# A change to a kernel

A Trainium2 kernel in raw Bass. Each change is traced through the code before it is run; then its result is given, and at the end why.

## The inputs

From the reference program:

~~~python
D_MODEL = 1024
BATCH = 1
SEQ = 256
DEPTH = 2
N_META = 16
D_MIX = D_MODEL
POOL_WIDTH = D_MIX // 4
POOL_WINDOWS = (2, 4, 8, 16)
POOL_GROUP = POOL_WIDTH // len(POOL_WINDOWS)
CONV_WIDTH = D_MIX // 4
CONV_K = 3
GLA_WIDTH = D_MIX // 2
GLA_HEADS = 4
GLA_DV = GLA_WIDTH // GLA_HEADS
GLA_DK = GLA_DV // 2
GLA_KW = GLA_HEADS * GLA_DK
GLA_GATE_RANK = 16
GLA_TAU = 16.0
GLA_CHUNK = 64
D_FF = 2816
FFN_RESID = 0.5
EPS = 1e-6
PROJ_SIZES = (POOL_WIDTH, CONV_WIDTH, CONV_WIDTH, CONV_WIDTH, GLA_KW, GLA_KW, GLA_WIDTH, GLA_GATE_RANK, GLA_WIDTH)
D_PROJ = sum(PROJ_SIZES)
kernel_name = 'hymba_pool_conv_gla_macaron_block'
_drawn_inputs = setup_inputs
def setup_inputs(seed: int = 0) -> dict:
    key = jax.random.key(seed)
    ks = jax.random.split(key, 22)
    f32 = jnp.float32
    nrm = lambda k, shape, s: jax.random.normal(k, shape, f32) * s
    gain = lambda k, shape: 1.0 + 0.02 * jax.random.normal(k, shape, f32)
    return {
        'x': nrm(ks[0], (BATCH, SEQ, D_MODEL), 1.0),
        'meta': nrm(ks[1], (N_META, D_MODEL), 1.0),
        'ffn1_pre': gain(ks[2], (DEPTH, D_MODEL)),
        'ffn1_post': gain(ks[3], (DEPTH, D_MODEL)),
        'ffn1_wg': nrm(ks[4], (DEPTH, D_MODEL, D_FF), D_MODEL ** -0.5),
        'ffn1_wu': nrm(ks[5], (DEPTH, D_MODEL, D_FF), D_MODEL ** -0.5),
        'ffn1_wd': nrm(ks[6], (DEPTH, D_FF, D_MODEL), D_FF ** -0.5),
        'mix_pre': gain(ks[7], (DEPTH, D_MODEL)),
        'mix_post': gain(ks[8], (DEPTH, D_MODEL)),
        'w_in': nrm(ks[9], (DEPTH, D_MODEL, D_PROJ), D_MODEL ** -0.5),
        'pool_w': nrm(ks[10], (DEPTH, len(POOL_WINDOWS), POOL_GROUP, POOL_GROUP), POOL_GROUP ** -0.5),
        'pool_scale': gain(ks[11], (DEPTH, POOL_WIDTH)),
        'conv_w': nrm(ks[12], (DEPTH, CONV_K, CONV_WIDTH), CONV_K ** -0.5),
        'gla_w2': nrm(ks[13], (DEPTH, GLA_GATE_RANK, GLA_KW), GLA_GATE_RANK ** -0.5),
        'gla_b2': nrm(ks[14], (DEPTH, GLA_KW), 0.01),
        'gla_norm': gain(ks[15], (DEPTH, GLA_WIDTH)),
        'w_out': nrm(ks[16], (DEPTH, D_MIX, D_MODEL), D_MIX ** -0.5),
        'ffn2_pre': gain(ks[17], (DEPTH, D_MODEL)),
        'ffn2_post': gain(ks[18], (DEPTH, D_MODEL)),
        'ffn2_wg': nrm(ks[19], (DEPTH, D_MODEL, D_FF), D_MODEL ** -0.5),
        'ffn2_wu': nrm(ks[20], (DEPTH, D_MODEL, D_FF), D_MODEL ** -0.5),
        'ffn2_wd': nrm(ks[21], (DEPTH, D_FF, D_MODEL), D_FF ** -0.5),
    }
def setup_inputs(seed=0):
    import zlib
    import numpy as np
    out = dict(_drawn_inputs(seed))
    spreads = {}
    factors = {'ffn1_post': 3.232,
     'mix_post': 2.691,
     'pool_scale': 12.181,
     'gla_b2': 8.0,
     'gla_norm': 13.593,
     'ffn2_pre': 4.072,
     'ffn2_post': 16.417}
    for name, (base, spread) in spreads.items():
        noise = np.random.default_rng([zlib.crc32(name.encode()), seed]).standard_normal(out[name].shape)
        drawn = base * np.exp(spread * noise) if base else spread * noise
        out[name] = __import__('jax').numpy.asarray(drawn.astype(out[name].dtype))
    for name, factor in factors.items():
        out[name] = (out[name] * factor).astype(out[name].dtype)
    return out
~~~

## The kernel

This version passes the check below. Parts that the changes do not touch are left out, as marked.

~~~python
from contextlib import ExitStack
import numpy as np
import concourse.bass as bass
from concourse import mybir
ALU = mybir.AluOpType
ACT = mybir.ActivationFunctionType
F32 = mybir.dt.float32
F32R = mybir.dt.float32r
I32 = mybir.dt.int32
U32 = mybir.dt.uint32
P = 128
NMETA = 16
D = 1024
KT = D // P
FF = 2816
FT = FF // P
GROUPS = FT // 2
HEADS = 4
EPS = 1e-6
RING = 4
UNIT = 2048
DOWN_K = (6, 6, 5, 5)
LOG_DECAY_MIN = -50.0
MIX_UNITS = 14
TAU = 16.0
WARM_START, WARM_BOUNDARY = 6, 3
C_QK = 1024
C_GLOW = 2048
PROJ = (("v0", 1536), ("v1", 1792), ("pool", 0), ("cb", 256), ("cc", 512), ("cu", 768), ("g0", 2064), ("g1", 2320))
OUT = {name: n + 1 for n, name in enumerate(("q", "k", "pool", "cb", "cc", "cu", "g0", "g1"))}
EVACS = len(OUT)
POOL_WINDOWS = (2, 4, 8, 16)
BASE = 4
LEVELS = (8, 16, 32)
MASKED = 1 + len(LEVELS)
TAILED = 3
JOBS = MASKED + 4
# ... lines 38 to 51 left out
def trunk(nc, x, meta, ffn1_pre, ffn1_post, ffn1_wg, ffn1_wu, ffn1_wd, mix_pre, mix_post, w_in,
          pool_w, pool_scale, conv_w, gla_w2, gla_b2, gla_norm, w_out,
          ffn2_pre, ffn2_post, ffn2_wg, ffn2_wu, ffn2_wd, consts, out):
    SEQ = x.shape[1]
    T = SEQ + NMETA
    DEPTH = w_in.shape[0]
    TAIL = T - 2 * P
    FFN_UNITS = 2 * GROUPS + 4 * len(DOWN_K)
    phases = []
    u0 = 0
    for layer in range(DEPTH):
        for kind in ("ffn1", "mix", "ffn2"):
# ... lines 64 to 71 left out
    NB = len(phases)
    def weights(ph):
        wg, wu, wd = (ffn1_wg, ffn1_wu, ffn1_wd) if ph["kind"] == "ffn1" else (ffn2_wg, ffn2_wu, ffn2_wd)
        tiled = lambda w: w[ph["layer"]].rearrange("(k p) n -> p k n", p=P)
        return tiled(wg), tiled(wu), tiled(wd)
    ctx = ExitStack()
    with ctx:
        def sb(name, shape, dt=F32):
            return ctx.enter_context(nc.sbuf_tensor(name, shape, dt))
        def sem(name):
            return ctx.enter_context(nc.semaphore(name))
# ... lines 83 to 102 left out
        sq_odd = sb("sq_odd", [P, 2, T])
        mean4 = sb("mean4", [P, T // 4])
        root4 = sb("root4", [P, T // 4])
        def mask(n, rows, cols):
            at = P + 2 * T + n * 32
            return cst[0:rows, at:at + cols].bitcast(U32)
        ffn_floats = 2 * FT * T + 8 * T
        PAD = 16
# ... lines 111 to 115 left out
        def place(name, shape, dt=F32):
            n = 4 * int(np.prod(shape[1:]))
            t = nc.alloc_sbuf_tensor_at(name, shape, dt, offset=arena_at + laid[0])
            laid[0] += n
            assert laid[0] <= arena_bytes, (name, laid[0], arena_bytes)
            return t
# ... lines 122 to 136 left out
        lt = place("lt", [P, 2, T])
        dec = place("dec", [P, 2, 2, T])
        qd = place("qd", [P, 2, 2, T])
        kd = place("kd", [P, 2, 2, T])
# ... lines 141 to 147 left out
        yq_lo = place("yq_lo", [P, 4, T], F32R)
        mid = place("mid", [P, 2, T // BASE])
        z_pad = place("z_pad", [P, 2, 2 + T])
        glow = z_pad[0:NMETA, 0, 2:2 + T]
        y_tmp = sq_odd
        inv_dec = lt
        c_b = lt
        y_head = v
        o_sq2 = kd
        sq_even = dec[:, 0]
        f_flat = f[:, :, :].rearrange("p k t -> p (k t)")
        n_win = 2 * (PAD + T)
        pool_in, win_a, win_b = (f_flat[:, i * n_win:(i + 1) * n_win].rearrange("p (a t) -> p a t", a=2)
                                 for i in range(3))
        ps = ctx.enter_context(nc.psum_tensor("ps", [P, 8, 512], F32))
        raw_in = [sem(f"raw_in{i}") for i in range(RING)]
        unit_hi = sem("unit_hi")
        unit_lo = sem("unit_lo")
        unit_used = sem("unit_used")
# ... lines 167 to 176 left out
        ones_set = sem("ones_set")
# ... lines 178 to 182 left out
        xl_ready = sem("xl_ready")
        sq_ready = sem("sq_ready")
        ss_pre = sem("ss_pre")
        pre_root = sem("pre_root")
        pre_inv = sem("pre_inv")
# ... lines 188 to 194 left out
        gate_ready = sem("gate_ready")
        silu_done = sem("silu_done")
        up_evac = sem("up_evac")
        hid_mul = sem("hid_mul")
        hid_hi_ready = sem("hid_hi_ready")
        hid_lo_ready = sem("hid_lo_ready")
        pair_out = sem("pair_out")
        sq_pair = sem("sq_pair")
        sq_used = sem("sq_used")
        ss_post = sem("ss_post")
        done_out = sem("done_out")
        m_evac = sem("m_evac")
        m_cleared = sem("m_cleared")
        half_done = sem("half_done")
        tile_done = sem("tile_done")
        z_mm = sem("z_mm")
        z_out = sem("z_out")
        lt_step = sem("lt_step")
        dec_arg = sem("dec_arg")
# ... lines 214 to 244 left out
        C = {}
# ... lines 246 to 254 left out
        def col(name, layer, i):
            base, per = C[name]
            c = base + layer * per + i
            return par[:, c:c + 1]
        def load_rows(eng, name, src, per, landed):
            r0 = C[name][0]
            if name == "conv_w":
                by_tile = src.rearrange("l j (a p) -> (l j a) p", p=P)
            else:
                by_tile = src.rearrange("l (a p) -> (l a) p", p=P)
            eng.dma_start(par_rows[r0:r0 + DEPTH * per, :], by_tile).then_inc(landed, 16)
        def f32(ap):
            return ap.bitcast(F32)
        def quarters(x_, t0):
            return x_[:, t0:T].rearrange("p (j t) -> p j t", j=4)
        def squares(blk, pair):
            if phases[blk]["kind"] == "mix":
                return sq_odd if pair % 2 else sq_even
            return sq_all[:, 2 * pair:2 * pair + 2]
        def spread(ph_t0, n):
            w = (T - ph_t0) // 4
            src = ps[:, 4:8, 0:w]
            return src if n == 1 else src.unsqueeze(1).to_broadcast([P, n, 4, w])
        def last_of(ph, what):
            return ph["u0"] + what + 1 + RING
        UP_UNITS = 2 * GROUPS
        def job_bank(j):
            return 4 + 2 * (j % 2)
        @block.sync
        def _(sp):
            def load(slot, value, *copies):
                sp.wait_ge(unit_lo, value)
                for dst, src in copies:
                    sp.dma_start(dst, src).then_inc(raw_in[slot], 16)
            def first_unit():
                wg, wu, _ = weights(phases[0])
                dst = raw[:, 0].rearrange("p (s k n) -> p s k n", s=2, k=4)
                sp.dma_start(meta_tok[:, :], meta).then_inc(x_in[0], 16)
                for half in range(2):
                    cols, ks = slice(half * 512, half * 512 + 512), slice(2 * half, 2 * half + 2)
                    for tt in range(2):
                        sp.dma_start(x_tok[:, tt, cols], x[0, tt * P:(tt + 1) * P, cols]).then_inc(x_in[half], 16)
                    if half:
                        sp.dma_start(dst[:, 0, ks], wg[:, ks, 0:256]).then_inc(raw_in[0], 16)
                    sp.dma_start(dst[:, 1, ks], wu[:, ks, 0:256]).then_inc(raw_in[0] if half else first_in, 16)
            def other_rows():
                for name, src, per in rows[1:]:
                    load_rows(sp, name, src, per, par_in)
            def constant_loads():
                sp.dma_start(cst[:, P:], consts[:, P:]).then_inc(masks_in, 16)
                sp.dma_start(w2[:, :, :], gla_w2.rearrange("l r n -> r l n")).then_inc(mix_in, 16)
                for l in range(DEPTH):
                    sp.dma_start(w_glow[:, l * KT:(l + 1) * KT, :],
                                 w_in[l].rearrange("(k p) n -> p k n", p=P)[:, :, C_GLOW:C_GLOW + NMETA])\
                      .then_inc(glow_in, 16)
                sp.wait_ge(zeroed, 1)
                for g in range(2):
                    sp.dma_start(wp[g * 64:g * 64 + 64, :, :, g * 64:g * 64 + 64].rearrange("c l a d -> c (l a) d"),
                                 pool_w.rearrange("l (a g) c d -> g c (l a) d", g=2)[g]).then_inc(mix_in, 16)
# ... lines 314 to 317 left out
                    def up_unit(j, value, cols):
                        slot = (u0 + j) % RING
                        dst = raw[:, slot].rearrange("p (s k n) -> p s k n", s=2, k=4)
                        ks = slice(4 * (j % 2), 4 * (j % 2) + 4)
                        load(slot, value, (dst[:, 0], wg[:, ks, cols]), (dst[:, 1], wu[:, ks, cols]))
# ... lines 323 to 345 left out
                    def block_unit(j, w, k0, nk, c0, n):
                        slot = (u0 + j) % RING
                        dst = raw[:, slot, 0:nk * n].rearrange("p (k n) -> p k n", k=nk)
                        half = nk // 2
                        load(slot, u0 + j + 1, (dst[:, 0:half], w[:, k0:k0 + half, c0:c0 + n]),
                             (dst[:, half:nk], w[:, k0 + half:k0 + nk, c0:c0 + n]))
# ... lines 352 to 363 left out
        def _(act):
            dummies = iter(range(tables.shape[1]))
            def load_table(function):
                n = next(dummies)
                act.activation(tables[:, n:n + 1], ones[:, 0:1], function)
            act.dma_start(cst[:, 0:P], consts[:, 0:P]).then_inc(ident_in, 16)
            load_rows(act, *rows[0], gain_in)
            act.dma_start(raw[:, 0, 0:512].rearrange("p (k n) -> p k n", k=2), weights(phases[0])[0][:, 0:2, 0:256])\
               .then_inc(first_in, 16)
            act.wait_ge(ones_set, 1)
            load_table(ACT.Copy)
            def high(slot, n, arrived, free):
                act.wait_ge(raw_in[slot], arrived)
                act.wait_ge(unit_used, free)
                act.activation(w_hi[:, slot, 0:n], raw[:, slot, 0:n], ACT.Copy).then_inc(unit_hi, 1)
            def high_unit(u, n):
                high(u % RING, n, 32 * (u // RING + 1), u + 1)
            def split_h(bnd, gain, layer, t0):
                for kk in range(KT):
                    act.wait_ge(h_ready, 8 * bnd + kk + 1)
                    act.activation(x_hi[:, kk, t0:T], h[:, kk, t0:T], ACT.Copy,
                                   scale=col(gain, layer, kk)).then_inc(xh_ready, 1)
                    act.activation(f[:, kk, t0:T], h[:, kk, t0:T], ACT.Square).then_inc(sq_ready, 1)
            def pair_evac(blk, pair, bank, t0, sem_, count):
                src = ps[:, bank:bank + 2, 0:T - t0]
                mix = phases[blk]["kind"] == "mix"
                if pair < 3:
                    act.wait_ge(sem_, count)
                    if pair == 2 and mix:
                        act.wait_ge(sq_used, 2 * phases[blk]["m"] + 1)
                    dst = squares(blk, pair)
                    act.activation(dst[:, :, t0:T], src, ACT.Square).then_inc(sq_pair, 1)
                    act.activation(f[:, 2 * pair:2 * pair + 2, t0:T], src, ACT.Copy).then_inc(pair_out, 1)
                else:
                    if mix:
                        act.wait_ge(sq_used, 2 * phases[blk]["m"] + 2)
                    dst = squares(blk, 3)
                    act.wait_ge(tile_done, blk + 1)
                    act.activation(dst[:, 0, t0:T], src[:, 0], ACT.Square).then_inc(sq_pair, 1)
                    act.wait_ge(sem_, count)
                    act.activation(dst[:, 1, t0:T], src[:, 1], ACT.Square).then_inc(sq_pair, 1)
            def high_x(kk):
                act.wait_ge(h_ready, kk + 1)
                act.activation(x_hi[:, kk, :], h[:, kk, :], ACT.Copy, scale=col("ffn1_pre", 0, kk)).then_inc(xh_ready, 1)
            def first_high(half):
                tiles = lambda w: w[:, 0].rearrange("p (s n) -> p s n", s=2)[:, :, 512 * half:512 * half + 512]
                if half:
                    act.wait_ge(raw_in[0], 32)
                else:
                    act.wait_ge(first_in, 32)
                act.activation(tiles(w_hi), tiles(raw), ACT.Copy).then_inc(unit_hi if half else first_hi, 1)
# ... lines 415 to 422 left out
            for kk in range(KT):
                act.activation(f[:, kk, :], h[:, kk, :], ACT.Square).then_inc(sq_ready, 1)
            act.wait_ge(eps_set, 1)
            load_table(ACT.Sqrt)
            for ph in phases:
# ... lines 428 to 432 left out
                w4 = (T - t0) // 4
                act.wait_ge(ss_pre, bnd + 1)
                act.activation(mean4[:, 0:w4], ps[:, 4, 0:w4], ACT.Sqrt, bias=eps[:, :],
                               scale=1.0 / D).then_inc(pre_root, 1)
# ... lines 437 to 439 left out
                if ph["kind"] != "mix":
                    fi = ph["f"]
                    def group(parity, ua, i4, i32, idx, dst, first=False):
                        high(ua % RING, UNIT, i32 + 32 * (ua // RING + 1), i4 + (ua + 1))
                        if first:
                            load_table(ACT.Silu)
                        act.wait_ge(gate_ready, idx)
                        act.activation(gate[:, parity, :, t0:T], gate[:, parity, :, t0:T], ACT.Silu)\
                           .then_inc(silu_done, 1)
                        high((ua + 1) % RING, UNIT, i32 + 32 * ((ua + 1) // RING + 1), i4 + (ua + 2))
                        act.wait_ge(hid_mul, idx)
                        act.activation(dst, up[:, parity, :, t0:T], ACT.Copy).then_inc(hid_hi_ready, 1)
# ... lines 452 to 468 left out
                else:
                    m, t1 = ph["m"], ph["t_out"]
                    def ahead(j):
                        high_unit(u0 + j, UNIT)
                    def decays(j):
                        act.wait_ge(dec_arg, JOBS * m + j + 1)
                        n = T if j < TAILED or j == JOBS - 1 else 2 * P
                        if j == 0:
                            act.activation(inv_dec[:, :, :], dec[:, 0], ACT.Exp, scale=-1.0 / TAU).then_inc(inv_exp, 1)
                            act.wait_ge(inv_exp, m + 1)
                        act.activation(dec[:, j % 2, :, 0:n], dec[:, j % 2, :, 0:n], ACT.Exp, scale=1.0 / TAU)\
                           .then_inc(dec_exp, 1)
# ... lines 481 to 545 left out
                    def high_y(dst, src, **kw):
                        act.activation(dst, src, ACT.Copy, **kw).then_inc(y_hi, 1)
# ... lines 548 to 557 left out
                    for p_ in range(2):
                        act.wait_ge(o_mm, 2 * m + p_ + 1)
                        act.activation(o_sq2[:, p_], ps[:, 4 + 2 * p_:6 + 2 * p_, 0:T], ACT.Square).then_inc(o_sq, 1)
                    act.wait_ge(o_sum, m + 1)
                    act.activation(la[:, 0, :], ps[:, 3, 0:T], ACT.Sqrt, bias=eps[:, :], scale=1.0 / P)\
# ... lines 563 to 592 left out
        def _(v_):
            own = [0]
            def mark(ins):
                ins.then_inc(dve, 1)
                own[0] += 1
                return own[0]
            def low(slot, n, count):
                v_.wait_ge(unit_hi, count)
                v_.tensor_tensor(w_lo[:, slot, 0:n], raw[:, slot, 0:n], f32(w_hi[:, slot, 0:n]), ALU.subtract)\
                  .then_inc(unit_lo, 1)
            def low_unit(u, n):
                low(u % RING, n, u + 1)
            def tok(r, a, t0):
                return r[:, t0:T].unsqueeze(1).to_broadcast([P, a, T - t0])
            def new_h(bnd, post, pre, layer, layer_pre, t0, final):
                def low_x(kk):
                    v_.wait_ge(xh_ready, 8 * bnd + kk + 1)
                    v_.scalar_tensor_tensor(x_lo[:, kk, t0:T], h[:, kk, t0:T], col(pre, layer_pre, kk),
                                            f32(x_hi[:, kk, t0:T]), ALU.mult, ALU.subtract).then_inc(xl_ready, 1)
                c = {}
                def scale(kk, n):
                    v_.wait_ge(pair_out, 4 * (bnd - 1) + kk // 2 + 1)
                    fq = f[:, kk, t0:T].rearrange("p (j t) -> p j t", j=4) if n == 1 else \
                        f[:, kk:kk + 2, t0:T].rearrange("p k (j t) -> p k j t", j=4)
                    c[kk] = c[kk + n - 1] = mark(v_.tensor_tensor(fq, fq, spread(t0, n), ALU.mult))
                def add(kk):
                    v_.wait_ge(dve, c[kk])
                    v_.scalar_tensor_tensor(h[:, kk, t0:T], f[:, kk, t0:T], col(post, layer, kk),
                                            h[:, kk, t0:T], ALU.mult, ALU.add).then_inc(h_ready, 1)
                v_.wait_ge(post_bc, bnd)
                for kk in range(KT):
# ... lines 624 to 628 left out
                if not final:
# ... lines 630 to 632 left out
                    if phases[bnd]["kind"] == "mix":
                        v_.wait_ge(pre_inv, bnd + 1)
                        v_.wait_ge(glow_mm, phases[bnd]["m"] + 1)
                        w4 = T // 4
                        for j in range(4):
# ... lines 638 to 641 left out
            def invert(root, count, done, t0):
                w4 = (T - t0) // 4
                v_.wait_ge(root, count)
                v_.reciprocal(root4[:, 0:w4], mean4[:, 0:w4]).then_inc(done, 1)
            def other_parameters():
                v_.wait_ge(ends_tr, 1 + KT + 1)
                c = mark(v_.tensor_copy(par[:, n_first:n_rows], ps[:, 6, T + n_first:T + n_rows]))
                v_.wait_ge(dve, c)
                for name in ("ffn1_post", "ffn2_post"):
                    cs = slice(C[name][0], C[name][0] + DEPTH * KT)
                    last = v_.tensor_scalar(par[:, cs], par[:, cs], 0.5, None, ALU.mult)
                c = mark(last)
                v_.wait_ge(dve, c)
                v_.sem_inc(par_ready, 1)
# ... lines 656 to 661 left out
            def first_low(half):
                tiles = lambda w: w[:, 0].rearrange("p (s n) -> p s n", s=2)[:, :, 512 * half:512 * half + 512]
                if half:
                    v_.wait_ge(unit_hi, 1)
                else:
                    v_.wait_ge(first_hi, 1)
                v_.tensor_tensor(tiles(w_lo), tiles(raw), f32(tiles(w_hi)), ALU.subtract)\
                  .then_inc(unit_lo if half else first_lo, 1)
            v_.wait_ge(ends_tr, 1)
            v_.tensor_copy(par[:, 0:n_first], ps[:, 7, T:T + n_first]).then_inc(par_ready, 1)
            def low_x(kk):
                v_.wait_ge(xh_ready, kk + 1)
                v_.scalar_tensor_tensor(x_lo[:, kk, :], h[:, kk, :], col("ffn1_pre", 0, kk),
                                        f32(x_hi[:, kk, :]), ALU.mult, ALU.subtract).then_inc(xl_ready, 1)
# ... lines 676 to 689 left out
            POST = {"ffn1": "ffn1_post", "mix": "mix_post", "ffn2": "ffn2_post"}
            PRE = {"ffn1": "ffn1_pre", "mix": "mix_pre", "ffn2": "ffn2_pre"}
            for ph in phases:
                u0, layer, bnd, t0 = ph["u0"], ph["layer"], ph["b"], ph["t_in"]
                low_unit(u0 + 3, UNIT)
                if ph["kind"] != "mix":
                    fi = ph["f"]
                    def group(parity, ua, i4, idx, first=False):
                        low(ua % RING, UNIT, i4 + (ua + 1))
                        if first:
                            v_.wait_ge(r_pre_out, bnd + 1)
                        v_.wait_ge(unit_used, i4 + (ua + 2))
                        v_.wait_ge(hid_lo_ready, idx)
                        bank = 4 * parity
                        v_.tensor_tensor(gate[:, parity, :, t0:T], ps[:, bank:bank + 2, 0:T - t0],
                                         tok(r_pre, 2, t0), ALU.mult).then_inc(gate_ready, 1)
                        v_.tensor_tensor(up[:, parity, :, t0:T], ps[:, bank + 2:bank + 4, 0:T - t0],
                                         tok(r_pre, 2, t0), ALU.mult).then_inc(up_evac, 1)
                        low((ua + 1) % RING, UNIT, i4 + (ua + 2))
# ... lines 709 to 730 left out
                    def ahead(j):
                        low_unit(u0 + j, UNIT)
                    def by_block(x_, bs, n):
                        return x_[:, :, 0:n].rearrange("p a (n s) -> p a n s", s=bs)
# ... lines 735 to 760 left out
                    def keys_of(j):
                        if j == 0:
                            return lambda x_: x_[:, :, :]
                        if j == JOBS - 1:
                            return (lambda x_: x_[:, :, 0:2 * P])
                        bs = 2 * BASE << (j - 1)
                        n, hf = (T if T % bs == 0 else 2 * P), bs // 2
                        return (lambda x_: by_block(x_, bs, n)[:, :, :, 0:hf])
                    def k_decay(j):
                        v_.wait_ge(dec_exp, JOBS * m + j + 1)
                        if j >= 2:
                            v_.wait_ge(job_mm, JOBS * m + j - 1)
                        keys = keys_of(j)
                        d = dec[:, j % 2] if j else inv_dec
                        v_.tensor_tensor(keys(kd[:, j % 2]), keys(k), keys(d), ALU.mult).then_inc(k_dec, 1)
# ... lines 776 to 789 left out
                    def low_y(n, kk, src):
                        v_.wait_ge(y_hi, 8 * m + n)
                        hi, lo = (yq_hi, yq_lo) if kk < 4 else (x_hi, x_lo)
                        v_.tensor_tensor(lo[:, kk, :], src, f32(hi[:, kk, :]), ALU.subtract).then_inc(y_lo, 1)
                    def out_of_psum(name, dst, bank, used, by=r_pre):
                        v_.wait_ge(unit_used, last_of(ph, used))
                        v_.tensor_tensor(dst, ps[:, bank:bank + 2, 0:T], tok(by, 2, 0), ALU.mult).then_inc(m_evac, 1)
# ... lines 797 to 871 left out
                    def gated(a):
                        v_.wait_ge(g_silu, 2 * m + a // 2 + 1)
                        return v_.scalar_tensor_tensor(y_head[:, a, :], ps[:, 4 + a, 0:T], col("gla_norm", layer, a),
                                                       g_out[:, a, :], ALU.mult, ALU.mult)
# ... lines 876 to 889 left out
                for n in range(2):
                    v_.wait_ge(sq_pair, 5 * bnd + 4 + n)
                    last = v_.tensor_copy(f[:, 6 + n, t_end:T], ps[:, 6 + n, 0:T - t_end])
                last.then_inc(pair_out, 1)
                invert(post_root, bnd + 1, post_inv, t_end)
                final = bnd == NB - 1
                nx = phases[min(bnd + 1, NB - 1)]
                new_h(bnd + 1, POST[ph["kind"]], PRE[nx["kind"]], layer, nx["layer"], t_end, final)
            v_.wait_ge(ends_tr, 2 + KT + 4)
            v_.tensor_copy(out_tok[:, 1, 512:1024], ps[:, 3, :]).then_inc(staged[3], 1)
        @block.gpsimd
        def _(pool):
            pool.memset(wp[:, :, :, :], 0.0).then_inc(zeroed, 1)
            pool.sem_inc(hid_lo_ready, 1)
            pool.sem_inc(hid_lo_ready, 1)
            for ph in phases:
                bnd, t0 = ph["b"], ph["t_in"]
                if ph["kind"] != "mix":
                    fi = ph["f"]
                    def group(parity, idx, dst_hi, dst_lo):
                        pool.wait_ge(silu_done, idx)
                        pool.wait_ge(up_evac, idx + 2)
                        pool.tensor_tensor(up[:, parity, :, t0:T], gate[:, parity, :, t0:T],
                                           up[:, parity, :, t0:T], ALU.mult).then_inc(hid_mul, 1)
                        pool.wait_ge(hid_hi_ready, idx)
                        pool.tensor_tensor(dst_lo, up[:, parity, :, t0:T], f32(dst_hi), ALU.subtract)\
                            .then_inc(hid_lo_ready, 1)
                    group(0, GROUPS * fi + 1, hid_hi[:, 0:2, t0:T], hid_lo[:, 0:2, t0:T])
                    with pool.Fori(0, GROUPS // 2) as i:
                        for g in (1, 2):
                            tiles = bass.ds(i * 4 + 2 * g, 2)
                            group(g % 2, i * 2 + (GROUPS * fi + g + 1), hid_hi[:, tiles, t0:T], hid_lo[:, tiles, t0:T])
                else:
                    m = ph["m"]
                    pool.wait_ge(ss_pre, bnd + 1)
                    pool.memset(s_c[:, :, :, :], 0.0)
                    pool.memset(s_last[:, :, :, :], 0.0)
                    pool.memset(s_all.rearrange("p c h t -> p (c h) t")[:, :, 0:P], 0.0)
                    pool.memset(z_pad[:, :, 0:2], 0.0)
                    pool.memset(qd[:, 1], 0.0)
                    pool.memset(kd[:, 1], 0.0)
                    for w in (pool_in, win_a, win_b):
# ... lines 932 to 934 left out
                    def q_decay(j):
                        pool.wait_ge(dec_exp, JOBS * m + j + 1)
                        if j >= 2:
                            pool.wait_ge(job_mm, JOBS * m + j - 1)
                        if j == 0:
                            queries = lambda x_: x_[:, :, :]
                        elif j == JOBS - 1:
                            queries = lambda x_: x_[:, :, 2 * P:T]
                        else:
                            bs = 2 * BASE << (j - 1)
                            n = T if T % bs == 0 else 2 * P
                            by = lambda x_: x_[:, :, 0:n].rearrange("p a (n s) -> p a n s", s=bs)
                            queries = lambda x_: by(x_)[:, :, :, bs // 2:bs]
                        pool.tensor_tensor(queries(qd[:, j % 2]), queries(q), queries(dec[:, j % 2]), ALU.mult)\
                            .then_inc(q_dec, 1)
                    pool.wait_ge(masks_in, 16)
                    pool.wait_ge(m_evac, EVACS * m + OUT["q"])
                    step = [8 * m]
                    def own(ins):
                        ins.then_inc(pool_own, 1)
                        step[0] += 1
                        pool.wait_ge(pool_own, step[0])
                    now = slice(PAD, PAD + T)
                    back = lambda n: slice(PAD - n, PAD - n + T)
                    lo_, hi_ = slice(0, 64), slice(64, P)
                    for j in range(3):
                        q_decay(j)
                    pool.wait_ge(m_evac, EVACS * m + OUT["pool"])
                    own(pool.tensor_tensor(win_a[:, :, now], pool_in[:, :, now], pool_in[:, :, back(1)], ALU.add))
                    own(pool.tensor_tensor(win_b[:, :, now], win_a[:, :, now], win_a[:, :, back(2)], ALU.add))
                    q_decay(3)
                    own(pool.tensor_tensor(y_tmp[lo_, 0, :], win_a[lo_, 0, now], inv_count[lo_, 0], ALU.mult))
                    own(pool.tensor_tensor(y_tmp[hi_, 0, :], win_b[hi_, 0, now], inv_count[hi_, 0], ALU.mult))
                    own(pool.tensor_tensor(win_a[:, 1, now], win_b[:, 1, now], win_b[:, 1, back(4)], ALU.add))
                    q_decay(4)
                    own(pool.tensor_tensor(y_tmp[lo_, 1, :], win_a[lo_, 1, now], inv_count[lo_, 1], ALU.mult))
                    own(pool.tensor_tensor(win_b[hi_, 1, now], win_a[hi_, 1, now], win_a[hi_, 1, back(8)], ALU.add))
                    own(pool.tensor_tensor(y_tmp[hi_, 1, :], win_b[hi_, 1, now], inv_count[hi_, 1], ALU.mult))
                    pool.tensor_tensor(y_tmp[:, :, :], y_tmp[:, :, :], pool_in[:, :, now], ALU.subtract)\
                        .then_inc(pool_win, 1)
                    assert step[0] == 8 * (m + 1)
                    for j in range(5, JOBS):
                        q_decay(j)
        @block.tensor
        def _(pe):
            def mm3(out_, wh, wl, xh, xl, first, last):
                pe.matmul(out_, wh, xh, start=first, stop=False)
                pe.matmul(out_, wh, xl, start=False, stop=False)
                return pe.matmul(out_, wl, xh, start=False, stop=last)
            def unit(slot, count, view, k_list, m_list, bank, xs, t0, k_first, k_last, high=None, low=None,
                     m_sets=None, after=None, before_last=None, at=-1, between=None):
                pe.wait_ge(unit_lo, count)
                xh, xl = xs
                m_sets = m_sets or [m_list]
                def low_part(kk, kg, ms_):
                    pe.wait_ge(*low(kg))
                    for mm in ms_:
                        last = pe.matmul(ps[:, bank + mm, 0:T - t0], view(w_hi, kk, mm), xl[:, kg, t0:T],
                                         start=False, stop=kg == k_last)
                    return last
                for n, ms_ in enumerate(m_sets):
                    for kk, kg in enumerate(k_list):
                        if before_last and n == len(m_sets) - 1 and kk == at % len(k_list):
                            before_last()
                        outs = [ps[:, bank + mm, 0:T - t0] for mm in ms_]
                        if high:
                            pe.wait_ge(*high(kg))
                        for o, mm in zip(outs, ms_):
                            if not high:
                                last = mm3(o, view(w_hi, kk, mm), view(w_lo, kk, mm), xh[:, kg, t0:T], xl[:, kg, t0:T],
                                           kg == k_first, kg == k_last)
                            else:
                                pe.matmul(o, view(w_hi, kk, mm), xh[:, kg, t0:T], start=kg == k_first, stop=False)
                                pe.matmul(o, view(w_lo, kk, mm), xh[:, kg, t0:T], start=False, stop=False)
                        if high and kk:
                            low_part(kk - 1, kg - 1, ms_)
                    if high:
                        last = low_part(kk, kg, ms_)
                    if after and n < len(m_sets) - 1 and after[n] is not None:
                        last.then_inc(after[n], 1)
                    if between and n == 0:
                        between()
                last.then_inc(unit_used, 1)
            def up_view(slot):
                def view(w, kk, mm):
                    tiles = w[:, slot].rearrange("p (s k n) -> p s k n", s=2, k=4)
                    return tiles[:, mm // 2, kk, (mm % 2) * P:(mm % 2 + 1) * P]
                return view
            def k_view(slot, nk, n):
                def view(w, kk, mm):
                    return w[:, slot, 0:nk * n].rearrange("p (k n) -> p k n", k=nk)[:, kk, mm * P:(mm + 1) * P]
                return view
            def add_tile(bank, src, t0, first, last):
                w4 = (T - t0) // 4
                for j in range(4):
                    ins = pe.matmul(ps[32 * j:32 * j + 32, bank, 0:w4], ones[:, 0:32],
                                    src[:, t0 + j * w4:t0 + (j + 1) * w4], start=first, stop=last)
                return ins
            def spread_roots(t0, done):
                w4 = (T - t0) // 4
                for j in range(4):
                    ins = pe.matmul(ps[:, 4 + j, 0:w4], ones[32 * j:32 * j + 1, 0:P], root4[32 * j:32 * j + 1, 0:w4],
                                    start=True, stop=True)
                ins.then_inc(done, 1)
            def sum_pair(blk, t0, pair):
                pe.wait_ge(sq_pair, 5 * blk + pair + 1)
                mix = phases[blk]["kind"] == "mix"
                if pair == 0 and mix:
                    pe.wait_ge(pair_out, 4 * blk + 2)
                for n in range(2):
                    last = add_tile(3, squares(blk, pair)[:, n], t0, pair == 0 and n == 0, False)
                if pair < 2 and mix:
                    last.then_inc(sq_used, 1)
            def sum_tile(blk, t0, n):
                pe.wait_ge(sq_pair, 5 * blk + 4 + n)
                last = add_tile(3, squares(blk, 3)[:, n], t0, False, n == 1)
                if n == 1:
                    last.then_inc(ss_post, 1)
            def opening(ph, view_of, t0):
                u0, bnd = ph["u0"], ph["b"]
                def spread_pre():
                    pe.wait_ge(pre_inv, bnd + 1)
                    if ph["kind"] == "mix":
                        pe.wait_ge(glow_out, ph["m"] + 1)
                    spread_roots(t0, pre_bc)
                def decay_gate():
                    pe.wait_ge(r_pre_out, bnd + 1)
                    pe.wait_ge(mix_in, 48)
                    for a in range(2):
                        last = pe.matmul(ps[:, 4 + a, 0:T], w2[:, ph["layer"], a * P:(a + 1) * P], glow, start=True,
                                         stop=True)
                    last.then_inc(z_mm, 1)
                def with_low(j):
# ... lines 1068 to 1079 left out
                for j in range(2):
# ... lines 1081 to 1084 left out
                    for kk in range(4):
                        kg = 4 * j + kk
                        if bnd == 0 and kg == 0:
                            pe.wait_ge(first_lo, 1)
                        if bnd == 0 and kg == 2:
                            pe.wait_ge(unit_lo, 1 + RING)
                        pe.wait_ge(xh_ready, 8 * bnd + kg + 1)
                        for mm in range(4):
                            o = ps[:, mm, 0:T - t0]
                            pe.matmul(o, view(w_hi, kk, mm), x_hi[:, kg, t0:T], start=kg == 0, stop=False)
                            pe.matmul(o, view(w_lo, kk, mm), x_hi[:, kg, t0:T], start=False, stop=False)
                    if bnd == 0 and j == 0:
                        with_low(0)
                if bnd == 0:
                    pe.wait_ge(par_in, 16 * (len(rows) - 1))
                    pe.wait_ge(h_ready, KT)
                    pe.transpose(ps[:, 6, T:T + n_rows], par_rows[0:n_rows, :], ident[0:n_rows, 0:n_rows])\
                      .then_inc(ends_tr, 1)
                pe.wait_ge(sq_ready, 8 * bnd + 8)
                for kk in range(KT):
                    last = add_tile(4, f[:, kk], t0, kk == 0, kk == KT - 1)
                last.then_inc(ss_pre, 1)
                if ph["kind"] == "mix":
                    pe.wait_ge(glow_ready, 1)
                    w4 = T // 4
                    for kk in range(KT):
                        for j in range(4):
                            last = pe.matmul(ps[32 * j:32 * j + NMETA, 5, 0:w4], w_glow[:, ph["layer"] * KT + kk, :],
                                             h[:, kk, j * w4:(j + 1) * w4], start=kk == 0, stop=kk == KT - 1)
                    last.then_inc(glow_mm, 1)
                if bnd:
                    with_low(0)
                    if ph["kind"] != "mix":
                        spread_pre()
                    with_low(1)
# ... lines 1120 to 1122 left out
            def stay_warm(bank, products):
                for _ in range(products):
                    pe.matmul(ps[:, bank, 0:T], ones[:, 0:P], ones[:, :], start=True, stop=True)
            for _ in range(RING):
                pe.sem_inc(unit_used, 1)
            pe.wait_ge(ones_set, 1)
            stay_warm(0, WARM_START)
# ... lines 1130 to 1146 left out
            for ph in phases:
                u0, layer, bnd, t0 = ph["u0"], ph["layer"], ph["b"], ph["t_in"]
                xs = (x_hi, x_lo)
                if ph["kind"] != "mix":
                    fi = ph["f"]
                    def group(parity, ja, i4, idx):
                        pe.wait_ge(up_evac, idx)
                        for j in range(2):
                            u = u0 + ja + j
                            unit(u % RING, i4 + (u + 1 + RING), up_view(u % RING), range(4 * j, 4 * j + 4), range(4),
                                 4 * parity, xs, t0, 0, KT - 1)
# ... lines 1158 to 1168 left out
                    def hid_tile(kg):
                        return (hid_lo_ready, GROUPS * fi + kg // 2 + 1 + 2)
                    for pair in range(KT // 2):
                        if pair >= 2:
                            pe.wait_ge(pair_out, 4 * bnd + pair - 1)
                        k0 = 0
                        for j, nk in enumerate(DOWN_K):
                            u = d0 + 4 * pair + j
                            kw = {}
                            if pair == 0:
                                kw = dict(high=hid_tile, low=hid_tile)
                            if pair == 3 and j == 3:
                                def all_sums():
                                    for p_ in range(3):
                                        sum_pair(bnd, t0, p_)
                                    sum_tile(bnd, t0, 0)
                                kw = dict(m_sets=[[0], [1]], after=[tile_done], before_last=all_sums)
                            unit(u % RING, u + 1 + RING, k_view(u % RING, nk, 256), range(k0, k0 + nk), range(2),
                                 4 + 2 * (pair % 2), hid, t0, 0, FT - 1, **kw)
                            k0 += nk
                    sum_tile(bnd, t0, 1)
                    t_end = t0
                else:
                    m, t1 = ph["m"], ph["t_out"]
                    t_end = t1
                    names = [n_ for n_, _ in PROJ]
                    def part(name, bank, k0, k1):
                        u = u0 + 2 + names.index(name)
                        view = k_view(u % RING, 8, 256)
                        if k0 == 0:
                            pe.wait_ge(unit_lo, u + 1 + RING)
                        for kk in range(k0, k1):
                            for mm in range(2):
                                last = mm3(ps[:, bank + mm, 0:T], view(w_hi, kk, mm), view(w_lo, kk, mm), x_hi[:, kk, :],
                                           x_lo[:, kk, :], kk == 0, kk == KT - 1)
                        if k1 == KT:
                            last.then_inc(unit_used, 1)
                    def wait_out(name):
                        pe.wait_ge(m_evac, EVACS * m + OUT[name])
                    def taken(n):
                        pe.wait_ge(cp_out, MASKED * m + n)
                    def act_has(n):
                        pe.wait_ge(act_out, 5 * m + n)
# ... lines 1212 to 1215 left out
                        def score(s0, rows, r, at, a, s, t):
                            h_ = slice(64 * r, 64 * r + 64)
                            n = t.stop - t.start
                            return pe.matmul(ps[s0:s0 + rows, bank + r, at:at + n], kd[h_, j % 2, a, s], qd[h_, j % 2, a, t],
                                             start=True, stop=True)
# ... lines 1221 to 1307 left out
                    def out_unit(j, bank, **kw):
                        u = u0 + j
                        kh = 4 * (j % 2)
                        unit(u % RING, u + 1 + RING, k_view(u % RING, 4, 512), range(kh, kh + 4), range(4),
                             bank, xs if kh else (yq_hi, yq_lo), t1, 0, KT - 1, **kw)
                    def spread_o():
                        pe.wait_ge(o_inv, m + 1)
                        pe.wait_ge(og_done, m + 1)
                        for hh in range(HEADS):
                            last = pe.matmul(ps[:, 4 + hh, 0:T], ones[32 * hh:32 * hh + 1, 0:P],
                                             la[32 * hh:32 * hh + 1, 1, :], start=True, stop=True)
                        last.then_inc(o_bc, 1)
                    pe.wait_ge(o_root, m + 1)
                    y_waits = dict(high=lambda kg: (y_hi, 8 * m + kg + 1), low=lambda kg: (y_lo, 8 * m + kg + 1))
                    out_unit(10, 0, m_sets=[[2, 3], [0, 1]], between=lambda: wait_out("g1"), before_last=spread_o, at=2,
                             **y_waits)
                    out_unit(11, 0, **y_waits)
                    out_unit(12, 4)
                    out_unit(13, 4, m_sets=[[0, 1], [2], [3]], after=[half_done, tile_done],
                             between=lambda: (sum_pair(bnd, t1, 0), sum_pair(bnd, t1, 1)),
                             before_last=lambda: (sum_pair(bnd, t1, 2), sum_tile(bnd, t1, 0)))
                    sum_tile(bnd, t1, 1)
                pe.wait_ge(post_root, bnd + 1)
                stay_warm(3, 1)
                pe.wait_ge(post_inv, bnd + 1)
                pe.wait_ge(pair_out, 4 * bnd + 4)
                spread_roots(t_end, post_bc)
                stay_warm(3, WARM_BOUNDARY)
            for half in range(2):
                for tt in range(2):
# ... lines 1338 to 1342 left out
_INS = ["x", "meta", "ffn1_pre", "ffn1_post", "ffn1_wg", "ffn1_wu", "ffn1_wd", "mix_pre", "mix_post", "w_in",
        "pool_w", "pool_scale", "conv_w", "gla_w2", "gla_b2", "gla_norm", "w_out",
        "ffn2_pre", "ffn2_post", "ffn2_wg", "ffn2_wu", "ffn2_wd"]
def kernel(**inputs):
    import concourse.bacc as bacc
    from concourse.bass_utils import run_bass_kernel_spmd
    nc = bacc.Bacc("TRN2", target_bir_lowering=False, num_devices=1)
    arrays = {f"in_{n}": np.ascontiguousarray(inputs[n]) for n in _INS}
    arrays["in_consts"] = shape_constants(inputs["x"].shape[1] + NMETA)
    args = [nc.dram_tensor(n, a.shape, mybir.dt.from_np(a.dtype), kind="ExternalInput").ap()
            for n, a in arrays.items()]
    out = nc.dram_tensor("out", inputs["x"].shape, F32, kind="ExternalOutput").ap()
    trunk(nc, *args, out)
    r = run_bass_kernel_spmd(nc, [arrays], core_ids=[0])
    return r.results[0]["out"]
~~~

## The check

Each version is built for the chip and then run in the instruction-level simulator with its race detector on. The run must end, and the outputs must be finite and agree with the reference within bounds. A version can fail by a data race, a semaphore race, a deadlock, NaN or inf, wrong values, a read of memory that it has not written, or a refusal by the build. The simulator fills memory that was never written with NaN and refuses most reads of bytes that still belong to an earlier tile. The race detector takes semaphore waits and drains, with what follows from them, as order. Queue order serves between TensorE's matmuls and transposes, except in the row-tile case below; on another engine it does not order a compute instruction's write after an earlier compute instruction's read, whatever the distance. It also counts as data races, when nothing orders them, two engines on one PSUM bank and 32-partition quadrant, reads included; two matmuls from different row tiles of one tiling mode into one bank and quadrant; and two Pool instructions in which different Q7 cores both read or both write the same 16 partitions, the cores being counted from each operand's start partition. A wait on an engine's compute instruction covers its earlier compute instructions. Most reads of SBUF or PSUM bytes last written under another tensor's name are refused, padding included.

## Change 1, to the kernel above

~~~diff
--- before.py
+++ after.py
@@ -154,7 +154,6 @@
         c_b = lt
         y_head = v
         o_sq2 = kd
-        sq_even = dec[:, 0]
         f_flat = f[:, :, :].rearrange("p k t -> p (k t)")
         n_win = 2 * (PAD + T)
         pool_in, win_a, win_b = (f_flat[:, i * n_win:(i + 1) * n_win].rearrange("p (a t) -> p a t", a=2)
@@ -201,6 +200,9 @@
         pair_out = sem("pair_out")
         sq_pair = sem("sq_pair")
         sq_used = sem("sq_used")
+        sq_acc = sem("sq_acc")
+        sq_step = sem("sq_step")
+        h_acc = sem("h_acc")
         ss_post = sem("ss_post")
         done_out = sem("done_out")
         m_evac = sem("m_evac")
@@ -269,7 +271,7 @@
             return x_[:, t0:T].rearrange("p (j t) -> p j t", j=4)
         def squares(blk, pair):
             if phases[blk]["kind"] == "mix":
-                return sq_odd if pair % 2 else sq_even
+                return sq_odd if pair % 2 else dec[:, pair // 2]
             return sq_all[:, 2 * pair:2 * pair + 2]
         def spread(ph_t0, n):
             w = (T - ph_t0) // 4
@@ -389,14 +391,12 @@
                 mix = phases[blk]["kind"] == "mix"
                 if pair < 3:
                     act.wait_ge(sem_, count)
-                    if pair == 2 and mix:
-                        act.wait_ge(sq_used, 2 * phases[blk]["m"] + 1)
                     dst = squares(blk, pair)
                     act.activation(dst[:, :, t0:T], src, ACT.Square).then_inc(sq_pair, 1)
                     act.activation(f[:, 2 * pair:2 * pair + 2, t0:T], src, ACT.Copy).then_inc(pair_out, 1)
                 else:
                     if mix:
-                        act.wait_ge(sq_used, 2 * phases[blk]["m"] + 2)
+                        act.wait_ge(sq_used, phases[blk]["m"] + 1)
                     dst = squares(blk, 3)
                     act.wait_ge(tile_done, blk + 1)
                     act.activation(dst[:, 0, t0:T], src[:, 0], ACT.Square).then_inc(sq_pair, 1)
@@ -902,8 +902,27 @@
             pool.memset(wp[:, :, :, :], 0.0).then_inc(zeroed, 1)
             pool.sem_inc(hid_lo_ready, 1)
             pool.sem_inc(hid_lo_ready, 1)
+            def add_h_squares(bnd, t0):
+                pool.wait_ge(sq_ready, 8 * bnd + 1)
+                for kk in range(1, KT):
+                    pool.wait_ge(sq_ready, 8 * bnd + kk + 1)
+                    pool.tensor_tensor(f[:, 0, t0:T], f[:, 0, t0:T], f[:, kk, t0:T], ALU.add).then_inc(h_acc, 1)
+                    pool.wait_ge(h_acc, (KT - 1) * bnd + kk)
+            def add_squares(blk, pairs, t0):
+                acc = squares(blk, 0)
+                for pair in range(1, pairs):
+                    pool.wait_ge(sq_pair, 5 * blk + pair + 1)
+                    ins = pool.tensor_tensor(acc[:, :, t0:T], acc[:, :, t0:T], squares(blk, pair)[:, :, t0:T], ALU.add)
+                    ins.then_inc(sq_step, 1)
+                    step_[0] += 1
+                    pool.wait_ge(sq_step, step_[0])
+                if pairs == 2:
+                    pool.sem_inc(sq_used, 1)
+                pool.tensor_tensor(acc[:, 0, t0:T], acc[:, 0, t0:T], acc[:, 1, t0:T], ALU.add).then_inc(sq_acc, 1)
+            step_ = [0]
             for ph in phases:
                 bnd, t0 = ph["b"], ph["t_in"]
+                add_h_squares(bnd, t0)
                 if ph["kind"] != "mix":
                     fi = ph["f"]
                     def group(parity, idx, dst_hi, dst_lo):
@@ -919,6 +938,7 @@
                         for g in (1, 2):
                             tiles = bass.ds(i * 4 + 2 * g, 2)
                             group(g % 2, i * 2 + (GROUPS * fi + g + 1), hid_hi[:, tiles, t0:T], hid_lo[:, tiles, t0:T])
+                    add_squares(bnd, 3, t0)
                 else:
                     m = ph["m"]
                     pool.wait_ge(ss_pre, bnd + 1)
@@ -975,6 +995,7 @@
                     assert step[0] == 8 * (m + 1)
                     for j in range(5, JOBS):
                         q_decay(j)
+                    add_squares(bnd, 2, ph["t_out"])
         @block.tensor
         def _(pe):
             def mm3(out_, wh, wl, xh, xl, first, last):
@@ -1036,15 +1057,15 @@
                     ins = pe.matmul(ps[:, 4 + j, 0:w4], ones[32 * j:32 * j + 1, 0:P], root4[32 * j:32 * j + 1, 0:w4],
                                     start=True, stop=True)
                 ins.then_inc(done, 1)
-            def sum_pair(blk, t0, pair):
-                pe.wait_ge(sq_pair, 5 * blk + pair + 1)
-                mix = phases[blk]["kind"] == "mix"
-                if pair == 0 and mix:
+            def sum_pairs(blk, t0):
+                pe.wait_ge(sq_acc, blk + 1)
+                if phases[blk]["kind"] == "mix":
                     pe.wait_ge(pair_out, 4 * blk + 2)
-                for n in range(2):
-                    last = add_tile(3, squares(blk, pair)[:, n], t0, pair == 0 and n == 0, False)
-                if pair < 2 and mix:
-                    last.then_inc(sq_used, 1)
+                add_tile(3, squares(blk, 0)[:, 0], t0, True, False)
+                if phases[blk]["kind"] == "mix":
+                    pe.wait_ge(sq_pair, 5 * blk + 3)
+                    for n in range(2):
+                        add_tile(3, squares(blk, 2)[:, n], t0, False, False)
             def sum_tile(blk, t0, n):
                 pe.wait_ge(sq_pair, 5 * blk + 4 + n)
                 last = add_tile(3, squares(blk, 3)[:, n], t0, False, n == 1)
@@ -1100,10 +1121,8 @@
                     pe.wait_ge(h_ready, KT)
                     pe.transpose(ps[:, 6, T:T + n_rows], par_rows[0:n_rows, :], ident[0:n_rows, 0:n_rows])\
                       .then_inc(ends_tr, 1)
-                pe.wait_ge(sq_ready, 8 * bnd + 8)
-                for kk in range(KT):
-                    last = add_tile(4, f[:, kk], t0, kk == 0, kk == KT - 1)
-                last.then_inc(ss_pre, 1)
+                pe.wait_ge(h_acc, (KT - 1) * (bnd + 1))
+                add_tile(4, f[:, 0], t0, True, True).then_inc(ss_pre, 1)
                 if ph["kind"] == "mix":
                     pe.wait_ge(glow_ready, 1)
                     w4 = T // 4
@@ -1179,8 +1198,7 @@
                                 kw = dict(high=hid_tile, low=hid_tile)
                             if pair == 3 and j == 3:
                                 def all_sums():
-                                    for p_ in range(3):
-                                        sum_pair(bnd, t0, p_)
+                                    sum_pairs(bnd, t0)
                                     sum_tile(bnd, t0, 0)
                                 kw = dict(m_sets=[[0], [1]], after=[tile_done], before_last=all_sums)
                             unit(u % RING, u + 1 + RING, k_view(u % RING, nk, 256), range(k0, k0 + nk), range(2),
@@ -1324,8 +1342,7 @@
                     out_unit(11, 0, **y_waits)
                     out_unit(12, 4)
                     out_unit(13, 4, m_sets=[[0, 1], [2], [3]], after=[half_done, tile_done],
-                             between=lambda: (sum_pair(bnd, t1, 0), sum_pair(bnd, t1, 1)),
-                             before_last=lambda: (sum_pair(bnd, t1, 2), sum_tile(bnd, t1, 0)))
+                             before_last=lambda: (sum_pairs(bnd, t1), sum_tile(bnd, t1, 0)))
                     sum_tile(bnd, t1, 1)
                 pe.wait_ge(post_root, bnd + 1)
                 stay_warm(3, 1)
~~~

### Trace

1. Hunks in order.
 - Alias `sq_even = dec[:, 0]` removed.
 - Semaphores `sq_acc`, `sq_step`, `h_acc` added.
 - `squares` in a mix block: pair 0 in `dec[:, 0]`, pair 2 in `dec[:, 1]`, pairs 1 and 3 in `sq_odd`.
 - `pair_evac`: the `sq_used` wait of pair 2 is removed; that of pair 3 becomes m + 1.
 - Pool gains `add_h_squares` (in `f[:, 0]`) and `add_squares` (in `squares(blk, 0)`), called at the start and end of each phase.
 - PE: `sum_pair` becomes `sum_pairs` (bank 3); the opening waits on `h_acc` and makes one `add_tile(4, f[:, 0], ...)`.
 - Call sites: `all_sums`, and the last mix unit, which loses its `between`.

2. `add_h_squares` counts. At bnd 0 the Pool waits `sq_ready` 1, then for kk = 1 waits 2, adds `f[:, 1]` into `f[:, 0]`, and waits `h_acc` 1. At kk = 4 it waits `sq_ready` 5 and `h_acc` 4. At kk = 7 it waits 8 and 7. At bnd 1 it waits 9, 10..16 and `h_acc` 8..14. PE waits `7 * (bnd + 1)`: 7, then 14. Only the Pool increments `h_acc`, and each increment is awaited before the next, so no two can meet one wait in either order. ACT increments `sq_ready` 8 times a boundary, in the KT loop before the phases and in `split_h`. The counts agree.

3. Can Pool's in-place writes to `f[:, 0]` meet another accessor?
 - DVE's `add(kk)` reads `f[:, kk]` before its `h_ready`, which ACT waits for before squaring into that tile; Pool follows `sq_ready`. DVE's later scalings and adds touch later tiles.
 - A two-tile `scale` covers kk and kk + 1 together, before either `add`, since both get the same `c` mark.
 - Later writers are ACT's `pair_evac` copies and, in mix, DVE's `pool_in` and Pool's memsets. All come after PE's use of `f`: PE waits for the seventh add, reads `f[:, 0]`, and increments `ss_pre` before the units whose `unit_used` leads to those writers. Pool's own memsets follow `pool.wait_ge(ss_pre, bnd + 1)`.
 
 Nothing touches these bytes unordered.

4. Is anything lost with PE's direct `pe.wait_ge(sq_ready, 8 * bnd + 8)`? It also covered `h` for the glow products and the end of DVE's reads of banks 4 to 7. Pool now waits `sq_ready` 8·bnd + 8 before its seventh add, whose increment PE awaits, so the chain DVE, ACT, Pool, PE carries the same order. Bank 4 is written only after it. `add_tile(4, f[:, 0], t0, True, True)` starts each of four quadrants once; the sum over partitions of `f[:, 0]` is the former total of eight tiles. The first column t0 is `ph["t_in"]` on Pool. The printed parts of `opening` take t0 as an argument; the call is not printed, yet mix works from 0 and the previous `t_end` is the range of the new `h`.

5. `add_squares` in an ffn block, blk 0: pair 1 waits `sq_pair` 2, adds `sq_all[:, 2:4]` to `sq_all[:, 0:2]`, `sq_step` 1; pair 2 waits 3, adds `sq_all[:, 4:6]`, `sq_step` 2; then `acc[:, 0] += acc[:, 1]` with `sq_acc` 1. In mix, blk 1: waits `sq_pair` 7, adds `sq_odd` into `dec[:, 0]`, `sq_step` 3, then `sq_used` 1, then `sq_acc` 2. Phase 2 takes `sq_step` to 5. `step_` is bound before the first call. Each in-place add waits for the previous one, so there is no stale read inside Pool, and all operands are SBUF tensors starting at partition 0, so the same cores own the same partitions and GpSimd sees no PSUM.

6. Is the sum right? Ffn: pairs 0 to 2 folded into one tile, then `sum_tile` 0 and 1 add pair 3. Mix: pairs 0 and 1 folded, pair 2 read directly from `dec[:, 1]` in both columns, pair 3 from `sq_odd`. `add_tile(3, ..., True, False)` is the only start in bank 3's group; the stop comes with n == 1. All eight tiles enter once.

7. `dec[:, 1]` as pair 2's buffer. The last job is j = 7, so `dec[:, 1]` was read by DVE's `k_decay(7)` path or Pool's `q_decay(7)`. Can ACT's Square overwrite it too early? For j = 7 `k_decay` reads `dec[:, j % 2]` and increments `k_dec`; Pool increments `q_dec`. PE's job waits are in the left-out `job`, but its matmuls consume `kd` and `qd`, and ACT's pair 2 waits on `half_done`, raised inside unit 13 after the output projection that depends on those scores. The write therefore follows both reads. The bytes are written and read under the name `dec`, in the range t1:T on both sides. A left-out use of `sq_even` cannot be checked; its only printed use was `squares`.

8. Reuse of `sq_odd` in mix. Pair 3 overwrites what pair 1 left. ACT waits `sq_used` m + 1: 1 for the first mix, 2 for the second. Pool issues that `sem_inc` after `pool.wait_ge(sq_step, step_[0])`. Is a bare increment safe, being sequencer work that does not wait for completion? The wait before it holds until the add has completed, and the final fold reads only `dec`. The reader is done before the overwrite.

9. Bank 3 in mix. `out_unit(11, 0)` leaves products in banks 0 to 3; ACT must empty banks 2 and 3 first. `sum_pairs` keeps `pe.wait_ge(pair_out, 4 * blk + 2)` ahead of its first bank 3 write, and the Square precedes the Copy that raises it on ACT. In ffn, pairs use banks 4 to 7, so bank 3 holds none of their products; it held the last group's `up`, whose reading by DVE is covered by PE's `hid_lo_ready` wait, since Pool waits for `up_evac` first. No collision arises.

10. Deadlock. In unit 13, `before_last` runs at n = 2, kk = 3. By then set 0 has raised `half_done` and set 1 `tile_done`. PE waits `sq_acc`, which needs Pool, which needs `sq_pair` for pairs 0 and 1, which need unit 11: finished. `sq_pair` 5·blk + 3 needs `half_done`: raised. `sum_tile` 0 needs ACT's pair 3, which needs `sq_used` (Pool, no PE input beyond the above) and `tile_done`: raised. In ffn, Pool reaches `add_squares` after its groups, and pairs 1 and 2 are complete before unit j == 3 of pair 3. Pool's opening wait needs ACT squares only; in mix the later `q_decay` work follows `ss_pre`, which PE raises after `h_acc`. At the start the two `hid_lo_ready` increments and the `wp` memset precede the new wait. No cycle forms.

11. Next-phase writers over the squares. `sq_all` is placed in left-out lines, and the arena is shared between ffn and mix. Any later arena writer follows `ss_post`, the root, and new `h`; PE raised `ss_post` after awaiting `sq_acc`, which covers Pool's earlier reads, and after its own reads. Pool's own later writes to that area wait on `silu_done`, `up_evac` or `ss_pre`, past the same point.

12. Weighing: counts, buffers, PSUM groups and ordering close as far as the printed lines show. The riskiest new access is ACT's Square into `dec[:, 1]` without the former `sq_used` wait; it is closed by the separate buffer and by the `half_done` chain from the last decay job. What is left is the hidden lines: the body of `job` and any other use of `sq_even`. The forecast is that the version passes.

Verdict before the run: it passes the check (chance of passing: 85 in 100).

### Result

The version passed the check. It also gave the right result on a Trainium2 chip.

## Why change 1 passed

A near version failed with a data race:

~~~text
PsumBankConflict: PSUM bank conflict (core 0): PE WRITE(ps) and the earlier Activation READ(ps) both use PSUM bank 3, partitions 0-31, and nothing orders them: the earlier instruction is Activation instruction #179 and engine PE is only synchronized with Activation instructions through #178.
Prior Instruction I-995 : ACT Activation out=[dt.float32@f_set+544:[[2176, 128], [1, 544]]] in=[dt.float32@ps_set+1024:[[4096, 128], [512, 2], [1, 272]], 0, 1, 0] func=ActivationFunctionType.Copy  update:S[pair_out]++1
[cut]
~~~

From that version to this one:

~~~diff
--- before.py
+++ after.py
@@ -1060,7 +1060,8 @@
             def sum_pairs(blk, t0):
                 pe.wait_ge(sq_acc, blk + 1)
+                if phases[blk]["kind"] == "mix":
+                    pe.wait_ge(pair_out, 4 * blk + 2)
                 add_tile(3, squares(blk, 0)[:, 0], t0, True, False)
                 if phases[blk]["kind"] == "mix":
-                    pe.wait_ge(pair_out, 4 * blk + 2)
                     pe.wait_ge(sq_pair, 5 * blk + 3)
                     for n in range(2):
~~~

The tightest place is PSUM bank 3 in a mix block. Unit 11 leaves output products in banks 0 to 3. ACT empties banks 2 and 3 as pair 1: a Square that raises `sq_pair`, then a Copy into `f[:, 2:4]` that raises `pair_out`. PE then restarts bank 3 with `add_tile(3, squares(blk, 0)[:, 0], t0, True, False)`.

The new wait `pe.wait_ge(sq_acc, blk + 1)` reaches ACT only through Pool's `sq_pair` wait, so it covers the Square but not the Copy behind it. The line that covers the Copy is `pe.wait_ge(pair_out, 4 * blk + 2)`, placed before that `add_tile`.

The near version had this wait after the first `add_tile`. Its message shows the gap: a PE write and an ACT Copy reading `ps_set+1024` (element 1024, bank 2, with two 512 strides, so banks 2 and 3), update `S[pair_out]++1`, instruction #179, while PE was synchronized only through #178. That #178 is the Square is likely, from the order in `pair_evac`.

The rule is in the check's text and the message: two engines on one PSUM bank and quadrant, reads included, need an order. The PSUM page of the Trainium skill says such an overlap raises an error on the chip.

The trace in hindsight. Step 9 decided it: it named the `pair_out` wait before the first bank 3 write and noted that the Square precedes the Copy. Step 12 ranked `dec[:, 1]` as riskiest instead; the near run points to bank 3. Step 7 rested on the left-out `job`, and step 11 on the left-out placement of `sq_all`; the pass settles both for the simulator, along with any hidden use of `sq_even`.

To carry over. When a PE wait on one engine's result is replaced by a wait on a third engine that consumed it, check that every later read of the same PSUM bank by the first engine, here the Copy after the Square, is still awaited before PE writes that bank.
